# A change to a kernel

A Trainium2 kernel in raw Bass. Each change is traced through the code before it is run; then its result is given, and at the end why.

## The inputs

From the reference program:

~~~python
D_MODEL = 1024
BATCH = 1
SEQ = 512
DEPTH = 2
DEC_BATCH = 8
DEC_SEQ = 8
PAST_LEN = 2048
PAGE_SIZE = 128
N_EVEN = (DEPTH + 1) // 2
N_ODD = DEPTH // 2
RMS_EPS = 1e-6
D_A = D_MODEL // 2
POOL_WINDOWS = (2, 4, 8, 16)
POOL_GROUP = D_A // len(POOL_WINDOWS)
POOL_HIST = max(POOL_WINDOWS) - 1
H_B = 4
HD_B = 64
D_B = H_B * 2 * HD_B
Q_BLOCK = 128
D_C = D_MODEL // 2
CONV_W = 3
D_WINDOWS = ((128, 1), (512, 4), (2048, 16))
H_DG = 8
HD_D = 64
D_DG = H_DG * HD_D
D_FF = 4 * D_MODEL
D_IN_AB = D_A + 3 * D_B
D_IN_CD = 3 * D_C + 3 * len(D_WINDOWS) * D_DG
D_MIX_AB = D_A + D_B
D_MIX_CD = D_C + D_DG
kernel_name = "hybrid_pool_diffattn_shortconv_dilated_step"
_drawn_inputs = setup_inputs
def setup_inputs(seed: int = 0) -> dict:
    key = jax.random.key(seed)
    ks = jax.random.split(key, 24)
    f32 = jnp.float32
    n_pages = PAST_LEN // PAGE_SIZE
    n_pool = (DEC_BATCH * n_pages * 5) // 4
    def nrm(k, shape, scale=1.0):
        return jax.random.normal(k, shape, f32) * scale
    page_table = jax.random.permutation(ks[0], n_pool)[:DEC_BATCH * n_pages].reshape(DEC_BATCH, n_pages).astype(jnp.int32)
    d_bufs = [nrm(ks[1 + g], (N_ODD, DEC_BATCH, min(w, PAST_LEN), 2, H_DG, HD_D)) for g, (w, _) in enumerate(D_WINDOWS)]
    return {
        'x_prompt': nrm(ks[4], (BATCH, SEQ, D_MODEL)),
        'x_sample': nrm(ks[5], (DEC_BATCH, DEC_SEQ, D_MODEL)),
        'state_a_pool': nrm(ks[6], (N_EVEN, DEC_BATCH, POOL_HIST, D_A)),
        'cache_b_kv': nrm(ks[7], (N_EVEN, n_pool, PAGE_SIZE, 2, H_B, 2 * HD_B)),
        'state_c_conv': nrm(ks[8], (N_ODD, DEC_BATCH, CONV_W - 1, D_C)),
        'cache_d0_kv': d_bufs[0],
        'cache_d1_kv': d_bufs[1],
        'cache_d2_kv': d_bufs[2],
        'page_table': page_table,
        'norm_mix_g': 1.0 + nrm(ks[9], (DEPTH, D_MODEL), 0.05),
        'norm_mlp_g': 1.0 + nrm(ks[10], (DEPTH, D_MODEL), 0.05),
        'norm_out_g': 1.0 + nrm(ks[11], (D_MODEL,), 0.05),
        'w_in_ab': nrm(ks[12], (N_EVEN, D_MODEL, D_IN_AB), D_MODEL ** -0.5),
        'w_out_ab': nrm(ks[13], (N_EVEN, D_MIX_AB, D_MODEL), D_MIX_AB ** -0.5),
        'a_mix': nrm(ks[14], (N_EVEN, len(POOL_WINDOWS), POOL_GROUP, POOL_GROUP), POOL_GROUP ** -0.5),
        'a_scale': 1.0 + nrm(ks[15], (N_EVEN, D_A), 0.1),
        'b_lam': nrm(ks[16], (N_EVEN, 4, HD_B), 0.1),
        'b_subln_g': 1.0 + nrm(ks[17], (N_EVEN, 2 * HD_B), 0.05),
        'w_in_cd': nrm(ks[18], (N_ODD, D_MODEL, D_IN_CD), D_MODEL ** -0.5),
        'w_out_cd': nrm(ks[19], (N_ODD, D_MIX_CD, D_MODEL), D_MIX_CD ** -0.5),
        'c_conv_w': nrm(ks[20], (N_ODD, CONV_W, D_C), CONV_W ** -0.5),
        'w_up': nrm(ks[21], (DEPTH, D_MODEL, D_FF), D_MODEL ** -0.5),
        'w_down': nrm(ks[22], (DEPTH, D_FF, D_MODEL), D_FF ** -0.5),
    }
def setup_inputs(seed=0):
    import zlib
    import numpy as np
    out = dict(_drawn_inputs(seed))
    spreads = {}
    factors = {}
    for name, (base, spread) in spreads.items():
        noise = np.random.default_rng([zlib.crc32(name.encode()), seed]).standard_normal(out[name].shape)
        drawn = base * np.exp(spread * noise) if base else spread * noise
        out[name] = __import__('jax').numpy.asarray(drawn.astype(out[name].dtype))
    for name, factor in factors.items():
        out[name] = (out[name] * factor).astype(out[name].dtype)
    return out
~~~

## The kernel

This version passes the check below. Parts that the changes do not touch are left out, as marked.

~~~python
from contextlib import ExitStack, contextmanager
import numpy as np
import concourse.bass as bass
from concourse import mybir
F32 = mybir.dt.float32
F32R = mybir.dt.float32r
I32 = mybir.dt.int32
ALU = mybir.AluOpType
ACT = mybir.ActivationFunctionType
AX = mybir.AxisListType
ds = bass.ds
P = 128
D = 1024
KT_N = D // P
SEQ, NB, TS = 512, 8, 8
NS = NB * TS
N = SEQ + NS
NH = N // 2
EPS = 1e-6
# ... lines 20 to 24 left out
FF = 4 * D
T_AB, T_OA, T_M0 = 0, 16, 24
T_CD = T_M0 + 64
T_OC = T_CD + 48
T_M1 = T_OC + 8
T_END = T_M1 + 64
C = {}
_at = 0
for _n, _w in (("ident", 128), ("ones", 128), ("causal", 128), ("prev", 128), ("g2m", 128), ("rm2", 8), ("rm1", 4),
# ... lines 34 to 38 left out
def constants():
# ... lines 40 to 44 left out
    put("ones", np.ones((P, P)))
# ... lines 46 to 75 left out
class Tally:
    def __init__(self):
        self.n, self.terms = 0, []
    def add(self, k=1):
# ... lines 80 to 87 left out
    def loop(self, reg, per, first, end):
        start = self.n
        self.n = start - first * per
# ... lines 91 to 95 left out
        self.n = start + per * (end - first)
def build(nc, a):
    with ExitStack() as ctx:
        sem = lambda name: ctx.enter_context(nc.semaphore(name))
        pp = [ctx.enter_context(nc.psum_tensor(f"pp{i}", [P, 1024], F32)) for i in range(4)]
# ... lines 101 to 107 stand in the diff
        base = (base + 31) // 32 * 32
        def at(name, word, words, dt=F32):
            assert word + words <= total, (name, word + words, total)
            return nc.alloc_sbuf_tensor_at(name, [P, words], dt, offset=base + 4 * word)
        def tiles(t, n, first=0):
            return t[:, first * N:(first + n) * N].rearrange("p (k n) -> p k n", n=N)
# ... lines 114 to 117 left out
        W_TMP = W_PROJ + 16 * N
# ... lines 119 to 125 left out
        ahk, alk, bhk, blk = (tiles(t, 8) for t in (a_hi, a_lo, b_hi, b_lo))
# ... lines 127 to 135 left out
        r_h = rnorm[:, :].rearrange("p (h c) -> p h c", h=2)
        zbuf = at("zbuf", W_TMP + N, 2 * N)
        sqbuf = at("sqbuf", W_TMP + 3 * N, 2 * N)
        sqsum = at("sqsum", W_TMP + 5 * N, N)
        dummy = at("dummy", total - 8, 1)
        con = at("con", W_CONST, NC_)
        gains = at("gains", W_G, 64)
        cc = lambda n: con[:, C[n][0]:C[n][0] + C[n][1]]
        ident, ones = cc("ident"), cc("ones")
        G_MIX, G_MLP, G_OUT, G_SCALE, G_CONV, G_SUBLN = 0, 16, 32, 40, 44, 56
# ... lines 146 to 150 left out
        x_tok = at("x_tok", W_PROJ, 5 * D)[:, :].rearrange("p (t d) -> p t d", d=D)
# ... lines 152 to 194 left out
        orun1 = at("orun1", W_W + 2048, 1024)
        o_g = [at("o_g0", W_BH, 4 * N), at("o_g1", W_BL, 4 * N), at("o_g2", W_PROJ + 8 * N, 4 * N)]
        nm = [at(f"nm{g}", W_V + 512 * g, 512) for g in range(3)]
# ... lines 198 to 204 stand in the diff
        sum0 = stat0[:, 4:8].rearrange("p (u m) -> p u m", u=2)
        rs0 = stat0[:, 8:12].rearrange("p (u m) -> p u m", u=2)
# ... lines 207 to 216 left out
        tile_done, acc_free = sem("tile_done"), sem("acc_free")
        ahi_ready, a_ready = sem("ahi_ready"), sem("a_ready")
        bhi_ready, b_ready = sem("bhi_ready"), sem("b_ready")
        xsq_ready, sqs_done = sem("xsq_ready"), sem("sqs_done")
        ms_ready, v_ready, sqrt_ready = sem("ms_ready"), sem("v_ready"), sem("sqrt_ready")
# ... lines 222 to 230 left out
        hist_ps, hist_done, rows_ps, rows_done, rows_out = (sem(n) for n in
            ("hist_ps", "hist_done", "rows_ps", "rows_done", "rows_out"))
# ... lines 233 to 235 left out
        p1_s, p1_m, p1_e, p1_t, p1_pt, p1_pv, p1_o = (sem(f"p1_{n}") for n in
# ... lines 237 to 240 left out
        for L in range(2):
# ... lines 242 to 283 left out
        P0_SCORES, P0_WEIGHTS, P0_OUTPUT = pp[2], bank[7], bank[7][:, 0:P]
# ... lines 285 to 287 left out
        def beside(m, first, stage, last):
            s, rest = divmod(m - first, 2)
# ... lines 290 to 337 left out
        def _(sp):
# ... lines 339 to 351 left out
            def mlp_weights(L, t0):
                up, down = a["w_up"][L], a["w_down"][L].rearrange("(c k) n -> c k n", c=4)
                with sp.Fori(0, 4) as c:
# ... lines 355 to 357 left out
                    with sp.Fori(0, 2) as i:
                        for s in range(2):
                            sp.wait_ge(wlo_ready, (c * 8 + i * 2 + (t0 // 2 + 4 + s)) * 2 - 2)
# ... lines 361 to 378 left out
            def store_tokens(T, out_p, out_s, g):
                for c in range(5):
                    n = 5 * T + c
                    for kv, done in ((0, tk_done), (1, tv_done)):
# ... lines 383 to 385 left out
                        if c < 4:
                            src = k_tok[n % 2][:, :] if kv == 0 else v_all[:, c, :]
                            v = out_p[0, 0].rearrange("t v h e -> t v (h e)")[:, kv, :]
                            if T == 0:
                                dst = v[P * c:P * c + P, :]
                            elif g == 0:
                                dst = v
                            elif g == 1:
                                dst = v.rearrange("(l r) f -> r l f", r=4)[c]
                            else:
                                dst = v.rearrange("(l c r) f -> c r l f", c=4, r=4)[c]
                        else:
                            src = k_tok[n % 2][0:NS, :] if kv == 0 else v_s[0:NS, g, :]
                            v = out_s[0].rearrange("b t v h e -> b t v (h e)")
                            dst = v[:, v.shape[1] - TS:, kv, :]
                        sp.dma_start(dst, src).then_inc(kout[n % 2] if kv == 0 else vout, 16)
# ... lines 402 to 422 left out
            matrix(w_ab, T_AB, 16, first=1)
            unit(w_oa, 0, T_OA // 2, 0)
            unit(w_oa, 256, T_OA // 2 + 1, 1)
            sp.wait_ge(rows_done, 1)
# ... lines 427 to 429 left out
            sp.wait_ge(tile_done, T_AB + 16)
            cache_blocks(0)
            unit(w_oa, 512, T_OA // 2 + 2, 0)
            unit(w_oa, 768, T_OA // 2 + 3, 1)
            mlp_weights(0, T_M0)
            w_cd, w_oc = a["w_in_cd"][0], a["w_out_cd"][0]
            unit(w_cd, 0, T_CD // 2, 0)
            unit(w_cd, 256, T_CD // 2 + 1, 1)
            sp.wait_ge(b_ready, 8 + 32)
            sp.dma_start(conv_tok[0:16, :], a["state_c_conv"][0].rearrange("b t c -> (b t) c")).then_inc(s_hist, 16)
            for g, (first, end) in enumerate(((1, 7), (7, 10), (10, 12))):
                with sp.Fori(first, end) as i:
                    for s in range(2):
                        unit(w_cd, i * 512 + 256 * s, i * 2 + T_CD // 2 + s, s)
                if g == 0:
                    sp.wait_ge(rows_done, 2)
# ... lines 446 to 449 left out
            sp.wait_ge(tile_done, T_CD + 48)
            cache_blocks(1)
            sp.wait_ge(SS[1]["fin"], 1)
            unit(w_oc, 0, T_OC // 2, 0)
            unit(w_oc, 256, T_OC // 2 + 1, 1)
            unit(w_oc, 512, T_OC // 2 + 2, 0)
            unit(w_oc, 768, T_OC // 2 + 3, 1)
            mlp_weights(1, T_M1)
# ... lines 458 to 465 left out
            sp.wait_ge(vout, 16 * V_STORES[3])
            for i in range(2):
# ... lines 468 to 485 stand in the diff
                            hook()
                done = 0
                if peel or n_groups == 1:
                    four(group(0), True)
                    done = 1
                if n_groups - done == 1:
                    four(group(done), done == 0)
                elif n_groups > done:
                    with pe.Fori(done, n_groups) as i:
                        four(group(i), done == 0)
            def mean_square(f):
# ... lines 497 to 508 stand in the diff
                    dense(lambda i: c * 4 + (i + (G0 + 2)), 2, bhk, blk, b_ready, c * 8 + fb)
            def token_major(T, kb, g):
# ... lines 511 to 603 left out
            for k in range(KT_N):
                if k >= 2:
                    pe.wait_ge(x_ready, k - 1)
                for t in range(5):
                    rows = P if t < 4 else NS
                    last = pe.transpose(acc[k % 2][:, P * t:P * t + rows], x_tok[0:rows, t, P * k:P * k + P],
# ... lines 610 to 627 stand in the diff
                    h, qt = s // 4, s % 4
                    if s >= 1:
                        pe.wait_ge(p0_e, s)
# ... lines 631 to 651 left out
            def mixer_product(g):
# ... lines 653 to 657 left out
                for h in range(2):
                    last = pe.matmul(halves[2][:, h, :], a_mix[:, P * g:P * g + P], pk[:, g, NH * h:NH * h + NH],
# ... lines 660 to 671 left out
            for h in range(4):
                pe.wait_ge(sub_sq, h + 1)
                sq = zbuf[:, N * (h % 2):N * (h % 2) + N]
                for t in range(4):
                    pe.matmul(bank[7][:, 4 * t + h:4 * t + h + 1], sq[:, P * t:P * t + P], ones[:, 0:1],
                              start=True, stop=True)
                for r in (0, NS):
                    last = pe.matmul(bank[7][r:r + NS, 16 + h:17 + h], sq[:, SEQ:N], ones[:, 0:1],
# ... lines 680 to 682 left out
            for h in range(4):
# ... lines 684 to 687 left out
                pe.matmul(pp[1 + h % 2][:, 0:SEQ], ones, d[:, 0:SEQ], start=True, stop=True)
                pe.matmul(pp[1 + h % 2][:, SEQ:N], ones[0:NS, :], d[0:NS, SEQ:N], start=True,
                          stop=True).then_inc(sub_b, 1)
            pe.wait_ge(sub_t, 3)
# ... lines 692 to 699 stand in the diff
            last.then_inc(hist_ps, 1)
            def conv_rows():
                pe.wait_ge(pm_ready, 5)
# ... lines 703 to 715 left out
            def group_product(g, n, bk):
                c, par, its = units1[g][n]
                pe.wait_ge(p1_pt, its[-1] + 1)
                for t in range(4):
                    head, r = 2 * t + par, 64 * par
                    for k, it in enumerate(its):
# ... lines 722 to 736 stand in the diff
                    if s < 8:
                        for it in units1[g][s][2]:
# ... lines 739 to 746 left out
                    if s >= 3:
# ... lines 748 to 751 left out
                        if u >= 4 and u % 2 == 0:
                            pe.wait_ge(p1_o, u // 2 - 1)
# ... lines 754 to 763 left out
            def prompt_product(n):
                if n % 2 == 0:
                    pe.wait_ge(p1_o, 8 + n // 2)
                group_product(2, n, P1_OUTPUT)
            def statistics(n):
                if n == 0:
                    pe.wait_ge(p1_o, 12)
# ... lines 771 to 777 left out
            def factors(t):
# ... lines 779 to 781 left out
                for g in range(3):
                    last = pe.matmul(CB_BANKS[g][:, :], cc("sel8")[0:8, P * t:P * t + P], nm[g][0:8, :],
# ... lines 784 to 799 left out
            dense(lambda i: i + T_OC // 4, 2, bhk, blk, b_ready, 40)
            mlp(1, T_M1)
            def transpose_result(t):
# ... lines 803 to 805 left out
                for k in range(KT_N):
                    pe.wait_ge(y_ready, k + 1)
# ... lines 808 to 813 stand in the diff
                rows = P if t < 4 else NS
                last = pe.matmul(bank[4][0:rows, t:t + 1], sqsum[:, P * t:P * t + rows], ones[:, 0:1],
# ... lines 816 to 822 stand in the diff
        def _(dve):
            steps = Tally()
            def link(ins):
                ins.then_inc(dve_step, 1)
                dve.wait_ge(dve_step, steps.add())
            def split_lo(G, q):
                j = q % 2
                dve.wait_ge(whi_ready, G * 4 + (q + 1))
                dve.tensor_tensor(wlo_v[j], raw_v[q // 2][:, :, j, :], whi_v[j].bitcast(F32),
                                  ALU.subtract).then_inc(wlo_ready, 1)
            def dense(group, n_groups, evac, post=None, peel=False, hook=None, static=False, last=False):
                def four(G, i):
                    for q in range(4):
                        dve.wait_ge(tile_done, G * 4 + (q + 1))
                        if hook and q == 0 and isinstance(i, int) and i == 0:
                            hook()
                        evac(G, i, q)
                        if not (last and q >= 2 and i == n_groups - 1):
                            split_lo(*((G, q + 2) if q < 2 else (G + 1, q - 2)))
                        if post:
                            post(G, i, q)
                done = 0
                while done < n_groups and (static or n_groups - done == 1 or (peel and done == 0)):
                    four(group(done), done)
                    done += 1
                if done < n_groups:
                    with dve.Fori(done, n_groups) as i:
                        four(group(i), i)
# ... lines 851 to 864 stand in the diff
                def evac(G, i, q):
# ... lines 866 to 872 stand in the diff
                return evac
# ... lines 874 to 881 stand in the diff
                def post(G, i, q):
                    dve.wait_ge(bhi_ready, b0 + i * 4 + (q + 1))
                    at_ = ds(i * (4 * N) + q * N, N)
                    dve.tensor_tensor(b_lo[:, at_], sqbuf[:, N * (q % 2):N * (q % 2) + N], b_hi[:, at_].bitcast(F32),
                                      ALU.subtract).then_inc(b_ready, 1)
# ... lines 887 to 893 stand in the diff
                    dve.wait_ge(ahi_ready, 8 * f + k + 1)
                    dve.scalar_tensor_tensor(out=alk[:, k, :], in0=xk[:, k, :], scalar=gains[:, gcol + k:gcol + k + 1],
                                             in1=ahk[:, k, :].bitcast(F32), op0=ALU.mult,
                                             op1=ALU.subtract).then_inc(a_ready, 1)
# ... lines 898 to 904 stand in the diff
                G0, fb = t0 // 4, (8, 48)[L]
                dense(lambda i: i + G0, 2, up, up_post(fb), peel=True, hook=rms(1 + 2 * L))
                dense(lambda i: i + (G0 + 2), 2, down)
                with dve.Fori(1, 3) as c:
                    dense(lambda i: c * 4 + (i + G0), 2, up, up_post(c * 8 + fb))
                    dense(lambda i: c * 4 + (i + (G0 + 2)), 2, down)
                dense(lambda i: i + (G0 + 12), 2, up, up_post(24 + fb))
                if L == 0:
                    dense(lambda i: i + (G0 + 14), 2, down, fin_post(2, G_MIX + 8), static=True)
                else:
                    dense(lambda i: i + (G0 + 14), 2, down, result_post, static=True, last=True)
            def token_major(T, g):
                for c in range(5):
# ... lines 918 to 920 left out
                    dst, rows = (v_all[:, c, :], P) if c < 4 else (v_s[0:NS, g, :], NS)
                    dve.tensor_copy(dst, bank[6 + c % 2][0:rows, :]).then_inc(tv_done, 1)
            def sample_attention(L, orun, stat, other_work):
# ... lines 924 to 934 left out
                def maximum(b, i):
                    dve.wait_ge(S["s"], b * nb + (i + 1))
                    sb, w = SCORES, B["cols"][i]
                    if i < 4 and B["mask"][i]:
                        m = B["mask"][i]
                        sv = sb[:, 0:P * B["pages"][i]].rearrange("p (g n) -> p g n", n=P)
                        if m == "g0m":
                            link(dve.tensor_tensor(sb[:, 0:8], sb[:, 0:8], cc("g0m"), ALU.add))
                        else:
                            rm = {"rm2a": cc("rm2")[:, 0:4], "rm2b": cc("rm2")[:, 4:8], "rm1": cc("rm1")}[m]
                            link(dve.tensor_tensor(sv, sv, rm.unsqueeze(2).broadcast_to([P, 4, P]), ALU.add))
                            if m == "rm1":
                                link(dve.tensor_tensor(sv[:, :, 0], sv[:, :, 0], cc("k01"), ALU.add))
                    if i == nb - 1:
                        sv = sb[:, B["new_at"]:w].rearrange("p (g n) -> p g n", n=NS)
                        mv = cc("selfm").rearrange("p (g n) -> p g n", g=3)
                        link(dve.tensor_tensor(sv, sv, mv[:, 0:B["new"], ds(b * (-8) + 56, NS)], ALU.add))
# ... lines 952 to 957 left out
                def output(b, i):
# ... lines 959 to 968 left out
                    else:
                        link(dve.scalar_tensor_tensor(out=rdst, in0=run, scalar=al, in1=su, op0=ALU.mult, op1=ALU.add))
                        dve.scalar_tensor_tensor(out=odst, in0=ob, scalar=al, in1=pv, op0=ALU.mult,
                                                 op1=ALU.add).then_inc(S["o"], 1)
# ... lines 973 to 984 left out
            def sample_finish(L, orun, stat, o_feat):
# ... lines 986 to 990 left out
                if L == 0:
                    link(dve.tensor_scalar(rec, rec, neglam[:, 1:2], None, ALU.mult))
                else:
                    ov = orun[:, :].rearrange("p (b e) -> p b e", b=NB)
                    for hf in range(2):
                        o2 = ov[:, :, 64 * hf:64 * hf + 64]
                        link(dve.tensor_scalar(o2, o2, cc("halfm")[:, hf:hf + 1], None, ALU.mult))
                dve.tensor_tensor(comb, cc("sel").unsqueeze(1).broadcast_to([P, NB, 32]),
                                  rec.unsqueeze(2).broadcast_to([P, NB, 32]), ALU.mult).then_inc(S["fin"], 1)
# ... lines 1000 to 1002 left out
                                           bank[0][:, 0:256].rearrange("p (b i t) -> p b i t", b=NB, i=4)[:, :, t, :])
                last.then_inc(S["fin_d"], 1)
# ... lines 1005 to 1011 stand in the diff
                    dve.tensor_copy(xk[:, k, :], acc[k % 2][:, 0:N]).then_inc(x_ready, 1)
                if k >= 1:
                    fin_post(0, G_MIX)(0, 0, k - 1)
# ... lines 1015 to 1019 left out
            link(dve.tensor_tensor(lt, lv[:, :, 0, :], lv[:, :, 1, :], ALU.mult))
            dve.tensor_reduce(lam_t[:, 128:130], lt, AX.X, ALU.add).then_inc(lam_d, 1)
            dve.wait_ge(lam_e, 1)
            link(dve.tensor_tensor(neglam[:, 0:1], lam_t[:, 131:132], lam_t[:, 130:131], ALU.subtract))
            link(dve.tensor_scalar(neglam[:, 0:1], neglam[:, 0:1], -LAM_INIT, None, ALU.add))
            link(dve.scalar_tensor_tensor(out=neglam[:, 1:2], in0=cc("m01")[:, 1:2], scalar=neglam[:, 0:1],
                                          in1=cc("m01")[:, 0:1], op0=ALU.mult, op1=ALU.add))
            dense(lambda i: i, 1, to_proj(), peel=True, hook=rms(0))
            dve.wait_ge(hist_ps, 1)
            dve.tensor_copy(hist_f.rearrange("p g b c -> p g (b c)"),
                            bank[6].rearrange("p (g w) -> p g w", g=4)[:, :, 0:120]).then_inc(hist_done, 1)
# ... lines 1031 to 1037 stand in the diff
                qt, u = s % 4, s % 2
                nk = P * (qt + 1)
                dve.wait_ge(p0_s, s + 1)
                sv = P0_SCORES[:, :].rearrange("p (m n) -> p m n", m=2)
                diag = sv[:, :, P * qt:P * qt + P]
                link(dve.tensor_tensor(diag, diag, cc("causal").unsqueeze(1).broadcast_to([P, 2, P]), ALU.add))
# ... lines 1044 to 1048 left out
            def prompt_combine(n):
# ... lines 1050 to 1052 left out
                link(dve.tensor_scalar(rs0[:, u, 1:2], rs0[:, u, 1:2], neglam[:, 0:1], None, ALU.mult))
                e0, e1 = e4[u][0][:, 0:nk], e4[u][1][:, 0:nk]
                link(dve.tensor_scalar(e0, e0, rs0[:, u, 0:1], None, ALU.mult))
                dve.scalar_tensor_tensor(out=e0, in0=e1, scalar=rs0[:, u, 1:2], in1=e0, op0=ALU.mult,
                                         op1=ALU.add).then_inc(p0_a, 1)
# ... lines 1058 to 1070 left out
            dve.tensor_scalar(r_head, bank[7][:, 0:20], 1.0 / P, EPS, ALU.mult, ALU.add).then_inc(sub_v, 1)
            dve.wait_ge(sub_r, 1)
            link(dve.reciprocal(r_head, r_head))
            link(dve.tensor_scalar(r_head, r_head, 1.0 - LAM_INIT, None, ALU.mult))
            def diagonal(h):
                d = sqbuf[:, N * (h % 2):N * (h % 2) + N]
                dve.tensor_tensor(d[:, 0:SEQ].rearrange("p (t n) -> p t n", t=4),
                                  ident.unsqueeze(1).broadcast_to([P, 4, P]),
                                  r_head[:, h:16:4].unsqueeze(2).broadcast_to([P, 4, P]), ALU.mult)
                dve.tensor_scalar(d[0:NS, SEQ:N], ident[0:NS, 0:NS], r_head[0:NS, 16 + h:17 + h], None,
                                  ALU.mult).then_inc(sub_d, 1)
            diagonal(0)
            diagonal(1)
            for h in range(4):
                t1 = zbuf[:, N * (h % 2):N * (h % 2) + N]
                dve.wait_ge(sub_b, h + 1)
                dve.scalar_tensor_tensor(out=t1, in0=of0[:, h, :], scalar=gains[:, G_SUBLN:G_SUBLN + 1],
                                         in1=pp[1 + h % 2][:, 0:N], op0=ALU.mult, op1=ALU.mult).then_inc(sub_t, 1)
                if h < 2:
                    diagonal(h + 2)
                dve.wait_ge(bhi_ready, 5 + h)
                dve.tensor_tensor(blk[:, 4 + h, :], t1, bhk[:, 4 + h, :].bitcast(F32), ALU.subtract).then_inc(b_ready, 1)
# ... lines 1093 to 1099 stand in the diff
                            ).then_inc(hist_done, 1)
            dve.wait_ge(hist_done, 2)
            for k in range(4):
                link(dve.tensor_copy(zext[:, k, :, 2:10], pk[:, 4 + k, SEQ:N].rearrange("p (b c) -> p b c", b=NB)))
            dve.tensor_copy(dummy[:, :], cc("ones")[:, 0:1]).then_inc(pm_ready, 1)
            for k in range(4):
# ... lines 1106 to 1108 left out
                link(dve.tensor_scalar(y, z, w[2], None, ALU.mult))
                for j in (1, 0):
                    d = 2 - j
                    dve.scalar_tensor_tensor(out=ys, in0=zext[:, k, :, j:j + 8], scalar=w[j], in1=ys, op0=ALU.mult,
                                             op1=ALU.add)
                    link(dve.scalar_tensor_tensor(out=y[:, d:SEQ], in0=z[:, 0:SEQ - d], scalar=w[j], in1=y[:, d:SEQ],
                                                  op0=ALU.mult, op1=ALU.add))
                dve.tensor_tensor(y, y, pk[:, k, :], ALU.mult).then_inc(sub_t, 1)
            dve.wait_ge(rows_ps, 2)
            dve.tensor_copy(e2[0][:, :], bank[7]).then_inc(rows_done, 1)
            def group_maximum(g, n, scores):
                c, par, its = units1[g][n]
                d = neg1[:, g, c, 4 * par:4 * par + 4]
                for k, it in enumerate(its):
                    dve.wait_ge(p1_s, it + 1)
                    sv = scores(it).rearrange("p (h n) -> p h n", h=4)
                    link(dve.tensor_tensor(sv, sv, cc(items1[it][4]).unsqueeze(1).broadcast_to([P, 4, P]), ALU.add))
# ... lines 1126 to 1133 left out
            def group_output(g, n, bk):
# ... lines 1135 to 1137 left out
                for i in range(4):
                    dst, sr = tok_cols(og[:, i, 0:SEQ], g, units1[g][n][0]), src[:, i, :]
                    if g == 2:
                        sr = sr.rearrange("p (r l) -> p r l", r=4)
                    last = dve.tensor_copy(dst, sr)
                last.then_inc(p1_o, 1)
            for g in range(3):
                if g:
                    dve.wait_ge(qs_saved, 2 * (g + 1))
                if g < 2:
                    dense(lambda i: i + (T_CD // 4 + 3 + 3 * g), 3, to_proj())
# ... lines 1149 to 1151 left out
                                          ALU.subtract).then_inc(b_ready, 1)
                    if g == 0:
                        dve.wait_ge(b_ready, 44)
# ... lines 1155 to 1161 stand in the diff
                    dve.wait_ge(rows_out, 80)
                for s in range(8 + 3 if g < 2 else 0):
                    if s < 8:
# ... lines 1165 to 1168 left out
            def total_sums():
                dve.wait_ge(p1_e, len(items1))
                s0 = sum1[:, 0, 1:4, :]
                dve.tensor_tensor(s0, s0, sump[:, 1:4, :], ALU.add).then_inc(cb_t, 1)
            def statistics(n):
# ... lines 1174 to 1179 left out
                dst = (nm, sm)[n]
                for g in range(3):
                    src = CB_BANKS[g][0:8, :].rearrange("p (c n) -> p c n", c=4)
                    for c in range(4):
                        d, s_ = tok_cols(dst[g][0:8, :], g, c), src[:, c, :]
# ... lines 1185 to 1195 left out
            def group_factors():
                dve.wait_ge(cb_e, 3)
                for g in range(3):
                    last = dve.tensor_tensor(sm[g][0:8, :], sm[g][0:8, :], nm[g][0:8, :], ALU.mult)
                link(last)
                link(dve.tensor_tensor(low, sm[0][0:8, :], sm[1][0:8, :], ALU.add))
                link(dve.tensor_tensor(low, low, sm[2][0:8, :], ALU.add))
                link(dve.reciprocal(low, low))
                for g in range(3):
                    last = dve.tensor_tensor(nm[g][0:8, :], nm[g][0:8, :], low, ALU.mult)
                last.then_inc(cb_c, 1)
            of1 = tiles(o_g[0], 4)
            def combine(t):
                dve.wait_ge(cb_ps, t + 1)
                for g in range(3):
                    o = tiles(o_g[g], 4)[:, t, 0:SEQ]
                    last = dve.tensor_tensor(o, o, CB_BANKS[g][:, :], ALU.mult)
# ... lines 1213 to 1215 left out
                link(dve.tensor_tensor(o, o, tiles(o_g[1], 4)[:, t, 0:SEQ], ALU.add))
                link(dve.tensor_tensor(o, o, tiles(o_g[2], 4)[:, t, 0:SEQ], ALU.add))
# ... lines 1218 to 1233 left out
            split_lo(T_OC // 4, 0)
            split_lo(T_OC // 4, 1)
# ... lines 1236 to 1242 left out
            dense(lambda i: i + T_OC // 4, 2, down, fin_post(3, G_MLP + 8), static=True)
            mlp(1, T_M1)
            dve.wait_ge(ms_ready, 5)
            dve.tensor_scalar(r_tok, bank[4][:, 0:5], 1.0 / D, EPS, ALU.mult, ALU.add).then_inc(v_ready, 1)
# ... lines 1247 to 1249 left out
            for t in range(1, 5, 2):
                dve.wait_ge(yt_ps, t + 1)
                dve.wait_ge(yt_done, t)
                dve.tensor_scalar(y_tok[:, t, :], y_ps[t][:, :], r_tok[:, t:t + 1], None, ALU.mult).then_inc(yt_done, 1)
        @block.scalar
        def _(act):
            def split_hi(G, q, free=True):
                j = q % 2
                if j == 0:
                    act.wait_ge(raw_loaded[q // 2], G * 16 + 16)
                act.activation(whi_v[j], raw_v[q // 2][:, :, j, :], ACT.Copy).then_inc(whi_ready, 1)
            def dense(group, n_groups, post=None, peel=False, hook=None, static=False, last=False):
                def four(G, i):
                    for q in range(4):
                        act.wait_ge(tile_done, G * 4 + (q + 1))
                        if not (last and q >= 2 and i == n_groups - 1):
                            split_hi(*((G, q + 2) if q < 2 else (G + 1, q - 2)))
                        if hook and q == 0 and isinstance(i, int) and i == 0:
                            hook()
                        if post:
                            post(G, i, q)
                done = 0
                while done < n_groups and (static or n_groups - done == 1 or (peel and done == 0)):
                    four(group(done), done)
                    done += 1
                if done < n_groups:
                    with act.Fori(done, n_groups) as i:
                        four(group(i), i)
            def root(f):
                def go():
                    act.wait_ge(v_ready, f + 1)
                    act.activation(rnorm[:, :], rnorm[:, :], ACT.Sqrt).then_inc(sqrt_ready, 1)
                return go
            def up_post(s0, b0):
                def post(G, i, q):
# ... lines 1285 to 1288 left out
            def fin_post(f, gcol, ready, r0, hi=True, square=True):
                def post(G, i, q):
                    k = 4 * i + q
                    act.wait_ge(ready, r0 + k + 1)
                    if hi:
                        act.activation(ahk[:, k, :], xk[:, k, :], ACT.Copy,
                                       scale=gains[:, gcol + k:gcol + k + 1]).then_inc(ahi_ready, 1)
                    if not square:
                        return
                    if 8 * f + k >= 2:
                        act.wait_ge(sqs_done, 8 * f + k - 1)
                    act.activation(zbuf[:, N * (k % 2):N * (k % 2) + N], xk[:, k, :], ACT.Square).then_inc(xsq_ready, 1)
                return post
            def mlp(L, t0):
                G0, fb = t0 // 4, (8, 48)[L]
                dense(lambda i: i + G0, 2, up_post(32 * L, fb), peel=True, hook=root(1 + 2 * L))
                dense(lambda i: i + (G0 + 2), 2)
                with act.Fori(1, 3) as c:
                    dense(lambda i: c * 4 + (i + G0), 2, up_post(c * 8 + 32 * L, fb))
# ... lines 1308 to 1314 stand in the diff
                    act.wait_ge(tk_ps, n + 1)
                    if K_BEFORE[n]:
# ... lines 1317 to 1347 left out
            for k in range(KT_N + 2):
                if k < KT_N:
                    fin_post(0, G_MIX, x_ready, 0, square=False)(0, 0, k)
                if k in (4, 6):
                    split_hi(0, k // 2 - 2)
                if k >= 2:
                    fin_post(0, G_MIX, x_ready, 0, hi=False)(0, 0, k - 2)
            act.wait_ge(lam_d, 1)
            act.activation(lam_t[:, 130:132], lam_t[:, 128:130], ACT.Exp).then_inc(lam_e, 1)
            dense(lambda i: i, 4, peel=True, hook=root(0))
# ... lines 1358 to 1376 left out
            def prompt_work(m):
                beside(m, 1, prompt_stage, 16)
                if 35 <= m < 39:
                    g = m - 35
                    act.wait_ge(mix_ps, g + 1)
                    act.activation(pk[:, g, :].rearrange("p (h c) -> p h c", h=2), halves[2], ACT.Copy,
# ... lines 1383 to 1394 left out
            act.wait_ge(sub_v, 1)
            act.activation(r_head, r_head, ACT.Sqrt).then_inc(sub_r, 1)
# ... lines 1397 to 1403 stand in the diff
                c, par, its = units1[g][n]
                act.wait_ge(p1_m, 8 * g + n + 1)
                for k, it in enumerate(its):
                    if it >= 3:
                        act.wait_ge(p1_t, it - 2)
                    for t in range(4):
                        h = 4 * par + t
                        dst = sum1[:, g, c, h:h + 1] if k == 0 else sump[:, c, h:h + 1]
                        last = act.activation(e_p1[it % 3][:, P * t:P * t + P], scores(it)[:, P * t:P * t + P], ACT.Exp,
                                              bias=neg1[:, g, c, h:h + 1], accum_out=dst)
# ... lines 1414 to 1420 left out
            for g in range(3):
                if g < 2:
                    dense(lambda i: i + (T_CD // 4 + 3 + 3 * g), 3)
# ... lines 1424 to 1428 left out
                else:
                    dense(lambda i: i + (T_CD // 4 + 9), 2)
                    dense(lambda i: i + (T_CD // 4 + 11), 1, last=True)
# ... lines 1432 to 1453 left out
            split_hi(T_OC // 4, 0)
            split_hi(T_OC // 4, 1)
# ... lines 1456 to 1462 stand in the diff
            act.wait_ge(rtok_ready, 1)
            for t in range(0, 5, 2):
# ... lines 1465 to 1468 left out
                act.activation(y_tok[0:rows, t, :], y_ps[t][0:rows, :], ACT.Copy,
                               scale=r_tok[0:rows, t:t + 1]).then_inc(yt_done, 1)
        @block.gpsimd
        def _(pool):
            steps = Tally()
            def link(ins):
                ins.then_inc(pool_step, 1)
                pool.wait_ge(pool_step, steps.add())
            def sum_squares(f):
                for k in range(KT_N):
                    pool.wait_ge(xsq_ready, 8 * f + k + 1)
                    src = zbuf[:, N * (k % 2):N * (k % 2) + N]
                    if k == 0:
                        if f:
                            pool.wait_ge(ms_ready, f)
                        pool.tensor_copy(sqsum[:, :], src).then_inc(sqs_done, 1)
                    else:
                        pool.wait_ge(sqs_done, 8 * f + k)
                        pool.tensor_tensor(sqsum[:, :], sqsum[:, :], src, ALU.add).then_inc(sqs_done, 1)
# ... lines 1488 to 1491 left out
            def stage_queries(L, groups):
# ... lines 1493 to 1506 left out
                if L == 0:
                    pool.wait_ge(tile_done, T_AB + 16)
# ... lines 1509 to 1519 left out
            def copy(dst, src):
                pool.dma_start(dst, src).then_inc(outs[3], 16)
# ... lines 1522 to 1529 left out
            pool.wait_ge(hist_done, 1)
            pool.wait_ge(rows_ps, 1)
            for g in range(4):
# ... lines 1533 to 1540 left out
                for j in range(g + 1):
                    d, s, k = pool_a[:, (j + 1) % 2, :], pool_a[:, j % 2, :], 1 << j
                    ss_, sd = pool_s[:, j % 2, :, :], pool_s[:, (j + 1) % 2, :, :]
                    pool.tensor_tensor(sd[:, :, 2 * k - 1:23], ss_[:, :, 2 * k - 1:23], ss_[:, :, k - 1:23 - k], ALU.add)
                    link(pool.tensor_tensor(d[:, 16:528], s[:, 16:528], s[:, 16 - k:528 - k], ALU.add))
# ... lines 1546 to 1558 left out
            def piece(g, b, row, rows, cut):
                dst, src = kept(g)
# ... lines 1561 to 1571 left out
            pool.wait_ge(tile_done, T_CD + 48)
# ... lines 1573 to 1576 left out
            for q in range(4):
                pool.wait_ge(tile_done, T_M1 + 2 * q + 1)
                piece(2, NB - 1, QROWS * q, QROWS, QROWS * 1024 // 32)
            with pool.Fori(0, NB) as b:
                pool.wait_ge(tile_done, b * 2 + (T_M1 + 9))
                piece(1, b, 0, WIN[1] - TS, (WIN[1] - TS) * 1024 // 32)
            for b in range(0, NB, 4):
                pool.wait_ge(tile_done, T_M1 + 25 + b // 2)
                dst, src = kept(0)
# ... lines 1586 to 1609 left out
~~~

## The check

Each version is built for the chip and then run in the instruction-level simulator with its race detector on. The run must end, and the outputs must be finite and agree with the reference within bounds. A version can fail by a data race, a semaphore race, a deadlock, NaN or inf, wrong values, a read of memory that it has not written, or a refusal by the build. The simulator fills memory that was never written with NaN and refuses most reads of bytes that still belong to an earlier tile.

## Change 1, to the kernel above

~~~diff
--- before.py
+++ after.py
@@ -101,7 +101,7 @@
         bank = [pp[i // 2][:, 512 * (i % 2):512 * (i % 2) + 512] for i in range(8)]
         halves = [pp[i][:, :].rearrange("p (h c) -> p h c", h=2)[:, :, 0:NH] for i in range(4)]
         acc = pp[0:2]
-        acc_h = halves[0:2]
+        acc_h = halves
         base = nc.sbuf_base
         total = (nc.sbuf_usable_end - base) // 32 * 8 - 16
         ctx.enter_context(nc.sbuf_tensor("whole_map", [P, total], F32))
@@ -198,7 +198,7 @@
         sm = [at(f"sm{g}", W_V + 1536 + 512 * g, 512) for g in range(3)]
         y_feat = at("y_feat", W_A, KT_N * N)
         y_tok = at("y_tok", W_PROJ, 5 * D)[:, :].rearrange("p (t d) -> p t d", d=D)
-        y_ps = [pp[3], pp[0], pp[1], pp[3], pp[0]]
+        y_ps = [pp[0], pp[1], pp[3], pp[0], pp[1]]
         r_tok = rnorm[:, 0:5]
         r_head = rnorm[:, 0:20]
         neg0 = stat0[:, 0:4].rearrange("p (u m) -> p u m", u=2)
@@ -468,18 +468,20 @@
                 sp.wait_ge(kout[i], 16 * K_STORES[i])
         @block.tensor
         def _(pe):
-            def dense(group, n_groups, m_hi, m_lo, ready, ready_base, hook=None, peel=False):
+            def dense(group, n_groups, m_hi, m_lo, ready, ready_base, hook=None, peel=False, before3=None):
                 def four(G, first):
                     for q in range(4):
                         s = q % 2
                         pe.wait_ge(wlo_ready, G * 4 + (q + 1))
                         pe.wait_ge(acc_free, G * 4 + (q + 1))
+                        if before3 and first and q == 3:
+                            before3()
                         for k in range(KT_N):
                             if first and q == 0:
                                 pe.wait_ge(ready, ready_base + (k + 1))
                             for n, (w, m) in enumerate(((whi_v, m_hi), (whi_v, m_lo), (wlo_v, m_hi))):
                                 for h in range(2):
-                                    last = pe.matmul(acc_h[s][:, h, :], w[s][:, k, :], m[:, k, NH * h:NH * h + NH],
+                                    last = pe.matmul(acc_h[q][:, h, :], w[s][:, k, :], m[:, k, NH * h:NH * h + NH],
                                                      start=(k == 0 and n == 0), stop=(k == KT_N - 1 and n == 2))
                         last.then_inc(tile_done, 1)
                         if hook and first and q == 0:
@@ -497,12 +499,15 @@
                 def go():
                     pe.wait_ge(sqs_done, 8 * (f + 1))
                     for h in range(2):
-                        last = pe.matmul(halves[2][:, h, :], ones, sqsum[:, NH * h:NH * h + NH], start=True, stop=True)
+                        last = pe.matmul(halves[3][:, h, :], ones, sqsum[:, NH * h:NH * h + NH], start=True, stop=True)
                     last.then_inc(ms_ready, 1)
                 return go
+            def mean_read(f):
+                return lambda: pe.wait_ge(v_ready, f + 1)
             def mlp(L, t0):
                 G0, fa, fb = t0 // 4, 8 * (1 + 2 * L), (8, 48)[L]
-                dense(lambda i: i + G0, 2, ahk, alk, a_ready, fa, hook=mean_square(1 + 2 * L), peel=True)
+                dense(lambda i: i + G0, 2, ahk, alk, a_ready, fa, hook=mean_square(1 + 2 * L), peel=True,
+                      before3=mean_read(1 + 2 * L))
                 dense(lambda i: i + (G0 + 2), 2, bhk, blk, b_ready, fb)
                 with pe.Fori(1, 4) as c:
                     dense(lambda i: c * 4 + (i + G0), 2, ahk, alk, a_ready, fa)
@@ -610,18 +615,18 @@
                                         ident[0:rows, 0:rows])
                 last.then_inc(xt_ps, 1)
             pe.wait_ge(x_ready, 8)
-            dense(lambda i: i, 1, ahk, alk, a_ready, 0, hook=mean_square(0), peel=True)
+            dense(lambda i: i, 1, ahk, alk, a_ready, 0, hook=mean_square(0), peel=True, before3=mean_read(0))
             pe.wait_ge(s_hist, 32)
             for i in range(4):
                 last = pe.transpose(bank[6][:, P * i:P * i + 120], hist_tok[0:120, P * i:P * i + P],
                                     ident[0:120, 0:120])
             last.then_inc(hist_ps, 1)
-            pe.wait_ge(acc_free, 2 + T_AB + 4)
+            pe.wait_ge(acc_free, 4 + T_AB + 4)
             rows_of(0)
-            dense(lambda i: i + 1, 3, ahk, alk, a_ready, 0)
-            pe.wait_ge(acc_free, 2 + T_AB + 16)
             pe.wait_ge(hist_done, 1)
             pe.wait_ge(rows_done, 1)
+            dense(lambda i: i + 1, 3, ahk, alk, a_ready, 0)
+            pe.wait_ge(acc_free, 4 + T_AB + 16)
             token_major(0, 8, 0)
             def prompt_stage(s):
                 if s < 16:
@@ -692,8 +697,9 @@
             pe.wait_ge(SS[0]["fin_d"], 1)
             dense(lambda i: i + T_OA // 4, 2, bhk, blk, b_ready, 0)
             mlp(0, T_M0)
-            dense(lambda i: i + T_CD // 4, 3, ahk, alk, a_ready, 16, hook=mean_square(2), peel=True)
-            pe.wait_ge(acc_free, 2 + T_CD + 12)
+            dense(lambda i: i + T_CD // 4, 3, ahk, alk, a_ready, 16, hook=mean_square(2), peel=True,
+                  before3=mean_read(2))
+            pe.wait_ge(acc_free, 4 + T_CD + 12)
             pe.wait_ge(s_hist, 48)
             for i in range(4):
                 last = pe.transpose(bank[6][:, 16 * i:16 * i + 16], conv_tok[0:16, P * i:P * i + P], ident[0:16, 0:16])
@@ -722,15 +728,14 @@
                         last = pe.matmul(bk[r:r + 64, P * t:P * t + P], v_all[:, items1[it][3], 64 * head:64 * head + 64],
                                          pt_l1[it % 2][:, P * t:P * t + P], start=(k == 0), stop=(k == len(its) - 1))
                 last.then_inc(p1_pv, 1)
+            def conv_saved():
+                pe.wait_ge(hist_done, 2)
+                pe.wait_ge(rows_done, 2)
             for g in range(3):
                 dense(lambda i: i + (T_CD // 4 + 3 + 3 * g), 3, ahk, alk, a_ready, 16,
-                      hook=conv_rows if g == 0 else None, peel=(g == 0))
-                pe.wait_ge(acc_free, 2 + T_CD + 12 * (g + 2))
-                if g == 0:
-                    pe.wait_ge(hist_done, 2)
-                    pe.wait_ge(rows_done, 2)
-                else:
-                    pe.wait_ge(p1_o, 4 * g)
+                      hook=conv_rows if g == 0 else None, peel=True,
+                      before3=conv_saved if g == 0 else lambda: pe.wait_ge(p1_o, 4 * g))
+                pe.wait_ge(acc_free, 4 + T_CD + 12 * (g + 2))
                 token_major(1 + g, 4, g)
                 pe.wait_ge(q_scaled, 2 + g)
                 for s in range(8 + 3 if g < 2 else 0):
@@ -808,6 +813,7 @@
                     last = pe.transpose(y_ps[t][0:rows, P * k:P * k + P],
                                         y_feat[:, N * k + P * t:N * k + P * t + rows], ident)
                 last.then_inc(yt_ps, 1)
+            pe.wait_ge(acc_free, 4 + T_M1 + 61)
             transpose_result(0)
             pe.wait_ge(sqs_done, 8 * 5)
             for t in range(5):
@@ -816,7 +822,7 @@
                                  start=True, stop=True)
             last = pe.matmul(bank[4][NS:P, 4:5], sqsum[:, SEQ:N], ones[:, 0:1], start=True, stop=True)
             last.then_inc(ms_ready, 1)
-            pe.wait_ge(acc_free, 2 + T_END)
+            pe.wait_ge(acc_free, 4 + T_END)
             for t in range(1, 5):
                 transpose_result(t)
         @block.vector
@@ -851,14 +857,14 @@
             def rms(f):
                 def go():
                     dve.wait_ge(ms_ready, f + 1)
-                    dve.tensor_scalar(r_h, halves[2], 1.0 / D, EPS, ALU.mult, ALU.add).then_inc(v_ready, 1)
+                    dve.tensor_scalar(r_h, halves[3], 1.0 / D, EPS, ALU.mult, ALU.add).then_inc(v_ready, 1)
                     dve.wait_ge(sqrt_ready, f + 1)
                     link(dve.reciprocal(rnorm[:, :], rnorm[:, :]))
                 return go
             def to_proj(group0=0):
                 def evac(G, i, q):
                     dst = proj[:, ds(i * (4 * N) + (4 * group0 + q) * N, N)].rearrange("p (h c) -> p h c", h=2)
-                    dve.tensor_tensor(dst, acc_h[q % 2], r_h, ALU.mult).then_inc(acc_free, 1)
+                    dve.tensor_tensor(dst, acc_h[q], r_h, ALU.mult).then_inc(acc_free, 1)
                 return evac
             def to_proj_streams(group0=0):
                 L0 = NH // 16
@@ -866,7 +872,7 @@
                     dst = proj[:, ds(i * (4 * N) + (4 * group0 + q) * N, N)]
                     dp = dst[:, 0:SEQ].rearrange("p (r l) -> p r l", r=16)
                     rl = lambda v: v.rearrange("p (l r) -> p r l", r=16)
-                    a0, a1 = acc_h[q % 2][:, 0, :], acc_h[q % 2][:, 1, :]
+                    a0, a1 = acc_h[q][:, 0, :], acc_h[q][:, 1, :]
                     dve.tensor_tensor(dp[:, :, 0:L0], rl(a0), rl(rnorm[:, 0:NH]), ALU.mult)
                     dve.tensor_tensor(dp[:, :, L0:32], rl(a1[:, 0:SEQ - NH]), rl(rnorm[:, NH:SEQ]), ALU.mult)
                     dve.tensor_tensor(dst[:, SEQ:N], a1[:, SEQ - NH:NH], rnorm[:, SEQ:N], ALU.mult).then_inc(acc_free, 1)
@@ -874,8 +880,8 @@
             def up(G, i, q):
                 j = q % 2
                 z = zbuf[:, N * j:N * j + N]
-                dve.tensor_tensor(z.rearrange("p (h c) -> p h c", h=2), acc_h[j], r_h, ALU.mult).then_inc(acc_free, 1)
-                dve.wait_ge(acc_free, G * 4 + (q + 3))
+                dve.tensor_tensor(z.rearrange("p (h c) -> p h c", h=2), acc_h[q], r_h, ALU.mult).then_inc(acc_free, 1)
+                dve.wait_ge(acc_free, G * 4 + (q + 5))
                 dve.scalar_tensor_tensor(out=sqbuf[:, N * j:N * j + N], in0=z, scalar=0.0, in1=z, op0=ALU.max,
                                          op1=ALU.mult).then_inc(sq_up, 1)
             def up_post(b0):
@@ -887,7 +893,7 @@
                 return post
             def down(G, i, q):
                 xt = x[:, ds(i * (4 * N) + q * N, N)].rearrange("p (h c) -> p h c", h=2)
-                dve.tensor_tensor(xt, xt, acc_h[q % 2], ALU.add).then_inc(acc_free, 1)
+                dve.tensor_tensor(xt, xt, acc_h[q], ALU.add).then_inc(acc_free, 1)
             def fin_post(f, gcol):
                 def post(G, i, q):
                     k = 4 * i + q
@@ -898,7 +904,7 @@
                 return post
             def result_post(G, i, q):
                 k = 4 * i + q
-                dve.wait_ge(acc_free, 2 + T_M1 + 56 + k + 1)
+                dve.wait_ge(acc_free, 4 + T_M1 + 56 + k + 1)
                 dve.tensor_scalar(y_feat[:, N * k:N * k + N], xk[:, k, :], gains[:, G_OUT + k:G_OUT + k + 1], None,
                                   ALU.mult).then_inc(y_ready, 1)
             def mlp(L, t0):
@@ -1005,7 +1011,7 @@
             dve.wait_ge(gain_ps, 1)
             dve.tensor_copy(gains[:, 0:57], bank[7][:, 0:57]).then_inc(gain_ready, 1)
             dve.wait_ge(s_const, 16)
-            dve.tensor_scalar(dummy[:, :], cc("ones")[:, 0:1], 1.0, None, ALU.mult).then_inc(acc_free, 2)
+            dve.tensor_scalar(dummy[:, :], cc("ones")[:, 0:1], 1.0, None, ALU.mult).then_inc(acc_free, 4)
             for k in range(KT_N + 1):
                 if k < KT_N:
                     dve.wait_ge(xt_ps, k + 1)
@@ -1031,7 +1037,7 @@
             dve.wait_ge(rows_ps, 1)
             dve.tensor_copy(e2[0][:, :], bank[7]).then_inc(rows_done, 1)
             dense(lambda i: i + 1, 3, to_proj(1))
-            dve.wait_ge(acc_free, 2 + T_AB + 16)
+            dve.wait_ge(acc_free, 4 + T_AB + 16)
             dve.tensor_scalar(proj[:, 4 * N:8 * N], proj[:, 4 * N:8 * N], 0.125, None, ALU.mult).then_inc(q_scaled, 1)
             token_major(0, 0)
             def prompt_stage(s):
@@ -1093,7 +1099,7 @@
             dense(lambda i: i + T_OA // 4, 2, down, fin_post(1, G_MLP), static=True)
             mlp(0, T_M0)
             dense(lambda i: i + T_CD // 4, 3, to_proj(), peel=True, hook=rms(2))
-            dve.wait_ge(acc_free, 2 + T_CD + 12)
+            dve.wait_ge(acc_free, 4 + T_CD + 12)
             link(dve.tensor_tensor(proj[:, 4 * N:8 * N], proj[:, 4 * N:8 * N], proj[:, 8 * N:12 * N], ALU.mult))
             dve.wait_ge(hist_ps, 2)
             dve.tensor_copy(zext[:, :, :, 0:2], bank[6][:, 0:64].rearrange("p (k b c) -> p k b c", k=4, b=NB)
@@ -1155,7 +1161,7 @@
                 else:
                     dense(lambda i: i + (T_CD // 4 + 9), 2, to_proj_streams())
                     dense(lambda i: i + (T_CD // 4 + 11), 1, to_proj_streams(2), last=True)
-                dve.wait_ge(acc_free, 2 + T_CD + 12 * (g + 2))
+                dve.wait_ge(acc_free, 4 + T_CD + 12 * (g + 2))
                 dve.tensor_scalar(proj[:, 0:4 * N], proj[:, 0:4 * N], 0.125, None, ALU.mult).then_inc(q_scaled, 1)
                 token_major(1 + g, g)
                 if g == 0:
@@ -1308,7 +1314,7 @@
                     dense(lambda i: c * 4 + (i + (G0 + 2)), 2)
                 dense(lambda i: i + (G0 + 12), 2, up_post(24 + 32 * L, fb))
                 dense(lambda i: i + (G0 + 14), 2,
-                      fin_post(2 + 2 * L, G_MIX + 8, acc_free, 2 + t0 + 56, hi=(L == 0)), static=True, last=(L == 1))
+                      fin_post(2 + 2 * L, G_MIX + 8, acc_free, 4 + t0 + 56, hi=(L == 0)), static=True, last=(L == 1))
             def token_major(T):
                 for c in range(5):
                     n = 5 * T + c
@@ -1397,7 +1403,7 @@
             for h in range(4):
                 act.wait_ge(sub_t, h + 1)
                 act.activation(bhk[:, 4 + h, :], zbuf[:, N * (h % 2):N * (h % 2) + N], ACT.Copy).then_inc(bhi_ready, 1)
-            dense(lambda i: i + T_OA // 4, 2, fin_post(1, G_MLP, acc_free, 2 + T_OA), static=True)
+            dense(lambda i: i + T_OA // 4, 2, fin_post(1, G_MLP, acc_free, 4 + T_OA), static=True)
             mlp(0, T_M0)
             dense(lambda i: i + T_CD // 4, 3, peel=True, hook=root(2))
             def group_exp(g, n, scores):
@@ -1456,7 +1462,7 @@
             for t in range(4):
                 act.wait_ge(sub_t, 8 + t + 1)
                 act.activation(bhk[:, 4 + t, :], sqbuf[:, N * (t % 2):N * (t % 2) + N], ACT.Copy).then_inc(bhi_ready, 1)
-            dense(lambda i: i + T_OC // 4, 2, fin_post(3, G_MLP + 8, acc_free, 2 + T_OC), static=True)
+            dense(lambda i: i + T_OC // 4, 2, fin_post(3, G_MLP + 8, acc_free, 4 + T_OC), static=True)
             mlp(1, T_M1)
             act.wait_ge(v_ready, 5)
             act.activation(r_tok, r_tok, ACT.Sqrt).then_inc(sqrt_ready, 1)
~~~

### Trace

1. Hunks in order.
- `acc_h = halves`: accumulators become pp[0..3], banks 0-7, instead of pp[0..1].
- `y_ps`: pp[0], pp[1], pp[3], pp[0], pp[1].
- PE `dense`: gains `before3`, writes `acc_h[q]`; weights stay `w[s]`.
- `mean_square` writes `halves[3]` (banks 6, 7); new `mean_read` waits v_ready; `mlp` passes it.
- First PE dense gets `before3`; acc_free thresholds go 2 to 4; the hist_done and rows_done waits move above the three-group dense.
- T_CD dense: `before3`, constant 4.
- g loop: `peel=True`, `conv_saved` or a p1_o wait as `before3`.
- Result: new `acc_free, 4 + T_M1 + 61`, and `4 + T_END`.
- DVE: `rms` reads halves[3]; `to_proj`, `to_proj_streams`, `up`, `down` read `acc_h[q]`; `up` waits q + 5; `result_post` constant 4; the initial credit is 4; remaining constants.
- ACT: constants 4 in the `fin_post` calls.

2. Accumulator credits. The DVE posts `.then_inc(acc_free, 2)`, now 4, once. Tile n has q = n % 4 and waits `acc_free, G * 4 + (q + 1)` = n + 1. Tile 0 waits 1, tile 3 waits 4: met by the credit. Tile 4 (pp[0]) waits 5, which needs the evacuation of tile 0. Tile 60 waits 61, which needs tile 56. The last tile, T_END - 1, waits T_END, so tile T_END - 5 is out. The reuse distance of four matches four buffers. `up` waits G*4+q+5 = 4 + (n+1), its own evacuation, so z is complete. `result_post` and the `fin_post` bases all mean tile k evacuated. These counts close.

3. Weights. The slot is still s = q % 2, while PE may now run further ahead of evacuation. Tile q waits wlo_ready G*4+q+1. `split_lo` of tile n+2 waits whi_ready, and ACT issues that `split_hi` after tile_done n+1, so slot s is rewritten only after tile n has read it. On the DVE, `split_lo` for n+2 follows `evac` of n. So wlo_ready = n+3 also shows that the evacuation of tile n was issued earlier on a strict FIFO queue. PE is therefore held at most two tiles ahead of the DVE. This lead of two matters in step 5.

4. Mean square. Does `halves[3]` still hold an unread tile when `mean_square(f)` writes it? For f = 1, `pe.wait_ge(sqs_done, 8 * (f + 1))` depends on Pool, on xsq_ready, and on ACT's `act.wait_ge(ready, r0 + k + 1)` with r0 = 4 + T_OA, k = 7: all eight tiles evacuated. f = 2, 3 have the same chain. For f = 0, the earlier user of bank 7 is the gains copy, issued on the DVE before every x_ready; PE has waited x_ready 8. Tile 3 then overwrites pp[3]; `before3` waits v_ready f + 1, posted by the instruction that reads halves[3]. The DVE runs that hook after tile_done of tile 0, needing nothing from tile 3, so no cycle. Closed.

5. After the first dense. Tile 3 of group 0 now goes to `acc_h[3]` = pp[3], two halves of 288 columns: bank 6 columns 0-287 and bank 7 columns 0-287. The next PE lines are `pe.wait_ge(s_hist, 32)` and `last = pe.transpose(bank[6][:, P * i:P * i + 120], hist_tok...)`. These write bank 6 columns 0-119, 128-247, 256-375 and 384-503. Bank 6 is `pp[3][:, 0:512]`. Has the DVE read tile 3 by then? The reader is `dve.tensor_tensor(dst, acc_h[q], r_h, ALU.mult)` at q = 3, issued after tile_done 4.

6. Waits PE has passed from the first dense up to the transposes: wlo_ready 4, acc_free 4 (the credit alone meets it), sqs_done 8, v_ready 1, ready 8, s_hist 32. wlo_ready 4 is `split_lo((0, 3))`, issued after the evacuation of tile 1, so tiles 0 and 1 are ordered; tile 3 is not. The wait that would cover it, `pe.wait_ge(acc_free, 4 + T_AB + 4)` = 8, stands after the transposes and before `rows_of(0)`. The moved hist_done and rows_done waits are later still.

7. Could s_hist 32 itself carry the order? The DMAs posting its first 32 counts are in left-out lines. The printed third load follows `sp.wait_ge(b_ready, 8 + 32)` and only makes 48. An order would need those two loads to follow the evacuation of tile 3, whose first witnesses are acc_free 8 or wlo_ready 6; no printed line shows that. In the earlier code bank 6 was not an accumulator, so these transposes needed no such wait.

8. Effect. Matmuls and transposes complete in program order on TensorE, but nothing makes PE wait for the DVE. With hist_tok loaded, the transposes start right behind tile 3, while the DVE is only released by tile_done 4. They replace columns of the tile before or during the evacuation, and two engines touch one bank and quadrant together. The Trainium skill's PSUM page says that pairing is a PSUM_COLLISION and that same-bank accesses need a semaphore. Nothing printed makes TensorE wait for the DVE here, so the pair is unordered on every schedule.

9. `rows_of(0)` comes after acc_free 8; group 1 starts after hist_done 1 and rows_done 1, so its tile 3 on banks 6 and 7 is safe. The T_CD case has `pe.wait_ge(acc_free, 4 + T_CD + 12)` before its bank 6 transposes, which closes that twin site.

10. g loop. Does tile 2 on pp[2] meet old score or token reads? It waits wlo_ready for its own tile, and that split follows the evacuation of the group's tile 0, thus all earlier DVE work. It also needs whi_ready, hence earlier ACT work in order. Tile 3 has p1_o 4g or `conv_saved` as well. Whether `conv_rows` itself writes banks that hold live data is left out.

11. T_OA entry. pp[1] and pp[2] from the subln products were read before sub_t and b_ready; the first tile waits b_ready 1 to 8. bank[7] is read before sub_v, earlier on the same chain. Closed.

12. Results. `transpose_result(0)` on pp[0] waits acc_free 4 + T_M1 + 61, so tile T_M1 + 60, the last pp[0] user, is evacuated. The bank 4 sums follow sqs_done 40, whose ACT chain covers all eight final tiles. t = 3 reuses the buffer of t = 0, and t = 4 that of t = 1, as before. The wait for it is left out, but the distance is unchanged.

13. Weighing. The counts, mean square, loops and ending close. The hist transposes into bank 6 straight after tile 3 do not: DVE read against PE write, nothing printed between them, and met in the first group of the kernel. Wrong values would follow from it, but the race detector meets the unordered pair first. The one reservation is the unseen pair of s_hist loads. The forecast is a data race.

Verdict before the run: it fails with a data race (chance of passing: 6 in 100).

### Result

The version failed with a data race.

~~~text
PsumBankConflict: PSUM bank conflict (core 0): DVE READ(pp3) and the earlier PE WRITE(pp3) both use PSUM bank 6, partitions 0-31, and nothing orders them: the earlier instruction is PE instruction #239 and engine DVE is only synchronized with PE instructions through #235.
Prior Instruction I-1827 :  PE Matmult out=[dt.float32@pp3_set+384:[[1024, 128], [1, 120]]] in=[dt.float32@con_66_set:[[1592, 120], [1, 120]], dt.float32@hist_tok_91_set+384:[[512, 120], [1, 128]]] start_tensor_calc=True stop_tensor_calc=True is_transpose=True tile_size=(128, 128) tile_position=(0, 0)  update:S[hist_ps]++1
Current Instruction I-11088 : DVE TensorTensor wait:S[tile_done]>=4 out=[dt.float32@proj_60_set+1728:[[9216, 128], [1, 576]]] in=[dt.float32@pp3_set:[[1024, 128], [512, 2], [1, 288]], dt.float32@rnorm_61_set:[[576, 128], [1, 576]]] op=AluOpType.mult  update:S[acc_free]++1
~~~

## Trying a fix

Steps 5, 6 and 8 found this. PE #239 is the fourth `pe.transpose` of `hist_tok` into bank 6, and the DVE TensorTensor released by `tile_done` 4 is the evacuation of tile 3 from `pp3`. The repair must make PE wait for `acc_free` 8 before these transposes.

~~~diff
--- before.py
+++ after.py
@@ -617,4 +617,5 @@
             pe.wait_ge(x_ready, 8)
             dense(lambda i: i, 1, ahk, alk, a_ready, 0, hook=mean_square(0), peel=True, before3=mean_read(0))
+            pe.wait_ge(acc_free, 4 + T_AB + 4)
             pe.wait_ge(s_hist, 32)
             for i in range(4):
@@ -622,5 +623,4 @@
                                     ident[0:120, 0:120])
             last.then_inc(hist_ps, 1)
-            pe.wait_ge(acc_free, 4 + T_AB + 4)
             rows_of(0)
             pe.wait_ge(hist_done, 1)
~~~

The wait now covers the credit of 4 and the evacuations of tiles 0 to 3, so bank 6 is read before the transposes. `rows_of(0)` stays behind it in PE order. The DVE reaches those evacuations without `hist_ps`, so no cycle forms, and tile 4 cannot post a count before the wait. The T_CD transposes already have their wait. The remaining risk is a second bank conflict in left-out code, such as `conv_rows` or the entry to T_OC. Chance of passing: 85 in 100.

The patched version passed the check.

The run confirms that the bank conflict is gone and that no second one showed in the left-out code; the patched version was not run on a chip. The patch cures the fault: `acc_free` 8 is exactly the evacuation of tile 3, so no more order is added than bank 6 needs. It gives up the overlap of the `hist_tok` transposes with that evacuation. The four accumulators stay, and the printed T_CD twin needs no mending.

## Why change 1 failed

The rule that decides the case is that a PE write into a PSUM bank and quadrant has to wait until the DVE has read the tile that lies there; PE program order alone does not give this. It comes from the message and from the Trainium skill's PSUM page, by which a chip could raise PSUM_COLLISION here. Before the change `acc_h` ended at pp[1], so bank 6 held no tile.

The trace in hindsight. Steps 5, 6 and 8 decided it, and they hold. Step 7 rested on left-out loads that post the first 32 counts of `s_hist`; the failing run settles that they give no such order. Step 10 left open whether `conv_rows` writes live banks. The patched version has the same g loop and passed, so the simulator met no conflict there.

To carry over. When accumulators spread to more PSUM banks, list every other PE write into those banks and check that a wait for the evacuation of the last tile in that bank stands before it, not just somewhere after the same dense. Check the other direction too: the next tile in that bank must wait until what that write left has been read, as `hist_done` and `rows_done` do here.
